# A change to a kernel

A Trainium2 kernel in Tile for eight cores. Each change is traced through the code before it is run; then its result is given, and at the end why.

## The inputs

From the reference program:

~~~python
D_MODEL = 1024
BATCH = 1
SEQ = 512
DEPTH = 2
CHUNK = 64
Q_BLOCK = 128
EPS = 1e-6
ML_HEADS = 4
ML_HD = 256
ML_W = ML_HEADS * ML_HD
ML_CONV = 4
GLA_HEADS = 4
GLA_DK = 64
GLA_DV = 128
GLA_WK = GLA_HEADS * GLA_DK
GLA_W = GLA_HEADS * GLA_DV
GLA_RANK = 16
GLA_TAU = 16.0
DSA_HEADS = 4
DSA_HD = 128
DSA_W = DSA_HEADS * DSA_HD
IDX_HEADS = 8
IDX_DIM = 64
TOPK_MAX = 256
REL_BUCKETS = 32
REL_MAX_DIST = 128
D_MIX = ML_W + GLA_W + DSA_W
COLUMN_LAYOUT = (
    ('ml_q', ML_W), ('ml_k', ML_W), ('ml_v', ML_W), ('ml_o', ML_W), ('ml_z', ML_W),
    ('ml_i', ML_HEADS), ('ml_f', ML_HEADS),
    ('gla_q', GLA_WK), ('gla_k', GLA_WK), ('gla_v', GLA_W), ('gla_a', GLA_RANK), ('gla_r', GLA_W),
    ('dsa_q', DSA_W), ('dsa_k', DSA_W), ('dsa_v', DSA_W), ('dsa_z', DSA_W),
    ('idx_q', IDX_HEADS * IDX_DIM), ('idx_k', IDX_DIM), ('idx_w', IDX_HEADS),
)
N_IN = sum(width for _, width in COLUMN_LAYOUT)
kernel_name = 'hybrid_mlstm_gla_dsa_block'
def setup_float32(seed: int = 0) -> dict:
    key = jax.random.key(0)
    ks = jax.random.split(key, 16)
    f32 = jnp.float32
    def nrm(k, shape, scale):
        return jax.random.normal(k, shape, f32) * scale
    x = nrm(ks[0], (BATCH, SEQ, D_MODEL), 1.0)
    norm_g = 1.0 + nrm(ks[1], (DEPTH, D_MODEL), 0.02)
    w_in = nrm(ks[2], (DEPTH, D_MODEL, N_IN), D_MODEL ** -0.5)
    ml_conv_w = nrm(ks[3], (DEPTH, ML_CONV, 2 * ML_W), ML_CONV ** -0.5)
    ml_conv_b = nrm(ks[4], (DEPTH, 2 * ML_W), 0.02)
    ml_b_i = nrm(ks[5], (DEPTH, ML_HEADS), 0.1)
    ml_b_f = jnp.linspace(3.0, 6.0, ML_HEADS, dtype=f32)[None, :] + nrm(ks[6], (DEPTH, ML_HEADS), 0.1)
    ml_norm_g = 1.0 + nrm(ks[7], (DEPTH, ML_W), 0.02)
    gla_w_a = nrm(ks[8], (DEPTH, GLA_RANK, GLA_WK), GLA_RANK ** -0.5)
    gla_b_a = nrm(ks[9], (DEPTH, GLA_WK), 0.02)
    gla_norm_g = 1.0 + nrm(ks[10], (DEPTH, GLA_W), 0.02)
    dsa_q_g = 1.0 + nrm(ks[11], (DEPTH, DSA_HD), 0.02)
    dsa_k_g = 1.0 + nrm(ks[12], (DEPTH, DSA_HD), 0.02)
    w_out = nrm(ks[13], (DEPTH, D_MIX, D_MODEL), D_MIX ** -0.5)
    rel_bias = nrm(ks[14], (REL_BUCKETS, DSA_HEADS), 0.2)
    return {'x': x, 'norm_g': norm_g, 'w_in': w_in, 'ml_conv_w': ml_conv_w, 'ml_conv_b': ml_conv_b,
            'ml_b_i': ml_b_i, 'ml_b_f': ml_b_f, 'ml_norm_g': ml_norm_g, 'gla_w_a': gla_w_a,
            'gla_b_a': gla_b_a, 'gla_norm_g': gla_norm_g, 'dsa_q_g': dsa_q_g, 'dsa_k_g': dsa_k_g,
            'w_out': w_out, 'rel_bias': rel_bias}
def setup_float32(seed=0):
    import zlib
    import numpy as np
    out = dict(_drawn_inputs(seed))
    spreads = {}
    factors = {'ml_conv_b': 7.647,
     'ml_b_i': 64.0,
     'ml_norm_g': 4.67,
     'gla_b_a': 8.0,
     'gla_norm_g': 7.009,
     'dsa_q_g': 8.0,
     'dsa_k_g': 8.0,
     'rel_bias': 19.316}
    for name, (base, spread) in spreads.items():
        noise = np.random.default_rng([zlib.crc32(name.encode()), seed]).standard_normal(out[name].shape)
        drawn = base * np.exp(spread * noise) if base else spread * noise
        out[name] = jnp.asarray(drawn.astype(out[name].dtype))
    for name, factor in factors.items():
        out[name] = (out[name] * factor).astype(out[name].dtype)
    return out
def setup_inputs():
    return {k: jnp.asarray(v).astype(jnp.bfloat16) for k, v in setup_float32(0).items()}
~~~

## The kernel

This version passes the check below. Parts that the changes do not touch are left out, as marked.

~~~python
import math
import numpy as np
import ml_dtypes
from concourse import mybir, bass
ACT = mybir.ActivationFunctionType
ALU = mybir.AluOpType
AX = mybir.AxisListType
bf = mybir.dt.bfloat16
f32 = mybir.dt.float32
EPS = 1e-6
G8 = [list(range(8))]
OFF = {}
_o = 0
for _n, _w in (
    ("ml_q", 1024), ("ml_k", 1024), ("ml_v", 1024), ("ml_o", 1024), ("ml_z", 1024), ("ml_i", 4), ("ml_f", 4),
    ("gla_q", 256), ("gla_k", 256), ("gla_v", 512), ("gla_a", 16), ("gla_r", 512),
    ("dsa_q", 512), ("dsa_k", 512), ("dsa_v", 512), ("dsa_z", 512), ("idx_q", 512), ("idx_k", 64), ("idx_w", 8),
):
    OFF[_n] = _o
    _o += _w
ML = dict(q=0, k=256, v=512, o=768, z=1024, i=1280, f=1281, dk=1282, dv=1410)
GD = dict(iq=0, ik=512, iw=576, gq=584, gk=648, gv=712, gr=840, ga=968, dq=984, dz=1496)
WCOLS = 2008
NR = 8
NEG = -1e30
BIGN = -1e18
def input_shard_spec():
    return {}
# ... lines 29 to 53 left out
def kernel(tc, ins, outs):
    nc = tc.nc
    V, S, P, T, SY = nc.vector, nc.scalar, nc.gpsimd, nc.tensor, nc.sync
    pid = nc.partition_id()
# ... lines 58 to 61 left out
    c_idf = nc.inline_tensor(np.eye(128, dtype=np.float32), name="c_idf")
# ... lines 63 to 71 left out
    c_io = nc.inline_tensor(np.concatenate([np.tile(np.arange(8.0), (128, 1)), np.where(r < 64, -1 / 16, 1 / 16)[:, None], np.where(r < 64, np.log(0.125), 0.0)[:, None]], 1).astype(np.float32), name="c_io")
    with tc.sbuf_pool(name="sb", bufs=1) as sp, tc.psum_pool(name="ps", bufs=1) as pp, tc.tile_pool(name="dr", bufs=1, space=bass.MemoryType.DRAM) as dp:
        def mm(shape=(128, 512)):
            return pp.tile(list(shape), f32, name="mm", tag="mm", bufs=4)
        def tp(shape=(128, 512)):
            return pp.tile(list(shape), bf, name="tp", tag="tp", bufs=2)
        def ac(shape=(128, 512)):
            return pp.tile(list(shape), f32, name="ac", tag="ac", bufs=2)
        def tpf(shape=(128, 512)):
            return pp.tile(list(shape), f32, name="tpf", tag="tp", bufs=2)
        pools = [sp]
        def st(shape, dt=f32, name=None, **kw):
            return pools[-1].tile(list(shape), dt, name=name, **kw)
        def keep(shape, dt=f32, name=None, **kw):
            return sp.tile(list(shape), dt, name=name, tag=name, **kw)
        def local(fn, nm, *a):
            with tc.sbuf_pool(name=nm, bufs=1, reuse_waits="tile") as q:
                pools.append(q)
                fn(*a)
                pools.pop()
        xs = st([128, 4, 1024], bf, "xs", tag="big")
        xv = ins["x"][0].rearrange("(n p) d -> p n d", p=128)
        idb = st([128, 128], bf, "idb")
        S.dma_start(out=idb[:], in_=c_idb[:, :])
# ... lines 96 to 104 left out
        rbs = st([32, 4], bf, "rbs")
        g0 = st([128, 8], bf, "g0")
        idf = st([128, 128], f32, "idf")
        S.dma_start(out=g0[:], in_=ins["norm_g"][0].rearrange("(k p) -> p k", p=128))
        S.dma_start(out=ohs[:], in_=c_oh[:, bass.ds(384 - hd * 128, 640)])
        S.dma_start(out=rbs[:], in_=ins["rel_bias"][:, :])
        trm = st([128, 256], f32, "trm")
        trif, mskf = trm[:, 0:128], trm[:, 128:256]
        onesf = st([128, 128], f32, "onesf")
        V.memset(onesf[:], 1.0)
        zerb = st([1, 128], bf, "zerb")
        P.memset(zerb[:], 0.0)
        onecol = st([128, 1], bf, "onecol")
# ... lines 118 to 120 left out
        W = [st([128, 8, WCOLS], bf, f"W{l}") for l in range(2)]
        wo = []
        ysA = st([128, 512], bf, "ysA")
        ysB = st([128, 512], bf, "ysB")
        kvs = st([128, 1024], bf, "kvs")
        P.memset(kvs[:], 0.0)
        scr = dp.tile([128 * 2560], bf, name="scr")
        g0f = st([128, 8], f32, "g0f")
        def warm_pe(k, ps=None):
            if ps is None:
                ps = mm()
            for _ in range(k):
                T.matmul(ps[:], lhsT=biasT[:, 0, 0:128], rhs=biasT[:, 0, :], start=True, stop=True)
        def rsq(out, in_, n):
            P.tensor_scalar(out, in_, 1.0 / n, EPS, ALU.mult, ALU.add)
            P.tensor_tensor(out=out, in0=out, in1=mhalf[: out.shape[0], : out.shape[1]], op=ALU.pow)
# ... lines 137 to 141 left out
        PE = mybir.EngineType.PE
        POOL = mybir.EngineType.Pool
        def rs_vec():
            V.tensor_scalar(hrs[:], rs[:], 0.5, None, ALU.mult)
            V.tensor_tensor(rs2[:], rs[:], rs[:], ALU.mult)
            V.tensor_scalar(rsh[:], rs2[:], 0.5, None, ALU.mult)
        def rs_small(l):
            if l == 1:
                V.tensor_reduce(ss[:], rxx_[1][:, :, :].rearrange("p r (a t) -> p t r a", a=2), AX.XY, ALU.add)
                rsq(rs[:], ss[:], 1024.0)
                rs_vec()
        def rs_bcast():
            r2 = st([128, 2, 4], bf, "rs_hl")
            rb = st([128, 2, 4, 128], bf, "rb_hl")
            V.tensor_copy(r2[:, 0, :], rs[:])
            V.tensor_tensor(r2[:, 1, :], rs[:], r2[:, 0, :], ALU.subtract)
            V.tensor_copy(rb[:], r2[:].unsqueeze(3).to_broadcast([128, 2, 4, 128]))
            return rb
        def rs_spread(ps, rb):
            for n in range(4):
                for a in range(2):
                    T.matmul(ps[:, n * 128:(n + 1) * 128], lhsT=rb[:, a, n, :], rhs=idb[:], start=a == 0, stop=a == 1)
        rb128 = st([32, 4, 128], bf, "rb128", tag="ob")
        bsb = st([128, 4, 640], bf, "bsb", tag="yB")
        ss = st([128, 4], f32, "ss")
        sqj = st([128, 1024], bf, "sqj", tag="yA")
        sqd = st([128, 1024], bf, "sqd", tag="tr")
        xg0 = st([128, 8, 512], bf, "xg0", tag="X")
        PRE = tc.manual_schedule(engines={PE, mybir.EngineType.DVE, mybir.EngineType.Activation})
        PRE.__enter__()
        wps = ac()
        warm_pe(5, wps)
        def sq(n):
            S.activation(sqj[:], xs[:, n, :], ACT.Square, accum_out=ss[:, n:n + 1])
        pts = [pp.tile([128, 2, 512], bf, name="xt", tag=tg, bufs=nb) for tg, nb in (("mm", 4),) * 4 + (("tp", 2),) * 2 + (("ac", 2),)]
        where = [(0, 0), (0, 1), (1, 0), (2, 0), (3, 0), (4, 0), (5, 0), (6, 0)]
# ... lines 178 to 185 left out
        V.tensor_copy(g0f[:], g0[:])
        V.scalar_tensor_tensor(sqd[:], xs[:, 2, :], 1.0, xs[:, 2, :], ALU.mult, ALU.mult, accum_out=ss[:, 2:3])
        sq(3)
        for k in range(8):
            if k in (2, 4, 6):
                S.activation(xg0[:, k, :], xt[k], ACT.Copy, scale=g0f[:, k:k + 1])
            else:
                V.tensor_scalar(xg0[:, k, :], xt[k], g0f[:, k:k + 1], None, ALU.mult)
        warm_pe(6, wps)
        rsq(rs[:], ss[:], 1024.0)
        rs_vec()
        PRE.__exit__(None, None, None)
        X = [xg0[:, k, :] for k in range(8)]
        Xall = xg0[:, :, :]
        def load(l, dst, src, n):
            wv = ins["w_in"][l].rearrange("(k p) c -> p k c", p=128)
            return W[l][:, :, dst:dst + n], wv[:, :, src]
        def ml_loads(l):
            def ld(nm):
                o, i = load(l, ML[nm], bass.ds(hd * 256 + OFF["ml_" + nm], 256), 256)
                SY.dma_start(out=o, in_=i)
            c = Ctx()
            for nm, col in (("dk", "dsa_k"), ("dv", "dsa_v")):
                o, i = load(l, ML[nm], bass.ds(hd * 128 + OFF[col], 128), 128)
                SY.dma_start(out=o, in_=i)
            c.cw = st([128, 4, 4], bf, f"cw{l}")
            c.cb = st([128, 4], bf, f"cb{l}")
            if l == 0:
                SY.dma_start(out=idf[:], in_=c_idf[:, :])
            for m in ("i", "f"):
                o, i = load(l, ML[m], bass.ds(hd + OFF["ml_" + m], 1), 1)
                SY.dma_start(out=o, in_=i)
            ld("z")
            for a in range(2):
                SY.dma_start(out=c.cb[:, 2 * a:2 * a + 2], in_=ins["ml_conv_b"][l][bass.ds(hd * 256 + a * 1024, 256)].rearrange("(d p) -> p d", p=128))
                for d in range(2):
                    SY.dma_start(out=c.cw[:, a * 2 + d, :], in_=ins["ml_conv_w"][l][:, bass.ds(hd * 256 + a * 1024 + d * 128, 128)].rearrange("j p -> p j"))
            c.bif = st([128, 2], bf, f"bif{l}")
            SY.dma_start(out=c.bif[:, 0:1], in_=ins["ml_b_i"][l:l + 1, bass.ds(hd, 1)].partition_broadcast(128))
            SY.dma_start(out=c.bif[:, 1:2], in_=ins["ml_b_f"][l:l + 1, bass.ds(hd, 1)].partition_broadcast(128))
            ld("k")
            ld("q")
            for nm in ("v", "o"):
                ld(nm)
            c.g = st([128, 2], bf, f"mlg{l}")
            SY.dma_start(out=c.g[:], in_=ins["ml_norm_g"][l][bass.ds(hd * 256, 256)].rearrange("(d p) -> p d", p=128))
            return c
        def gd_loads(l, c, part):
            def small(o, i):
                SY.dma_start(out=o, in_=i)
            def head(nm, col, n):
                o, i = load(l, GD[nm], bass.ds(hd * n + OFF[col], n), n)
                SY.dma_start(out=o, in_=i)
            if part == 0:
                c.wa = st([16, 128], bf, f"wa{l}")
                c.small = st([128, 4], bf, f"gsm{l}")
                c.ikk = sp.tile([128, 8, 128], bf, name=f"ikk{l}", tag="ikk")
                o, i = load(l, GD["ik"], slice(OFF["idx_k"], OFF["idx_k"] + 72), 72)
                if l == 1:
                    wv = ins["w_in"][l].rearrange("(k p) c -> p k c", p=128)[:, :, OFF["idx_k"]:OFF["idx_k"] + 64]
                    for a in range(2):
                        SY.dma_start(out=c.ikk[:, :, a * 64:(a + 1) * 64], in_=wv)
                SY.dma_start(out=o, in_=i)
                for a in range(2):
                    o, i = load(l, a * 256, slice(OFF["idx_q"] + a * 256, OFF["idx_q"] + a * 256 + 256), 256)
                    SY.dma_start(out=o, in_=i)
            elif part == 1:
                head("gv", "gla_v", 128)
                head("gr", "gla_r", 128)
                o, i = load(l, GD["ga"], slice(OFF["gla_a"], OFF["gla_a"] + 16), 16)
                SY.dma_start(out=o, in_=i)
            elif part == 2:
                for a in range(2):
                    small(c.wa[:, a * 64:(a + 1) * 64], ins["gla_w_a"][l][:, bass.ds(hd * 64, 64)])
                    small(c.small[a * 64:(a + 1) * 64, 0:1], ins["gla_b_a"][l][bass.ds(hd * 64, 64)].unsqueeze(1))
                head("gq", "gla_q", 64)
                head("gk", "gla_k", 64)
                small(c.small[:, 1:2], ins["gla_norm_g"][l][bass.ds(hd * 128, 128)].unsqueeze(1))
                small(c.small[:, 2:3], ins["dsa_q_g"][l].unsqueeze(1))
                small(c.small[:, 3:4], ins["dsa_k_g"][l].unsqueeze(1))
            else:
                nm = "q" if part == 3 else "z"
                o, i = load(l, GD["d" + nm], slice(OFF["dsa_" + nm], OFF["dsa_" + nm] + 512), 512)
                SY.dma_start(out=o, in_=i)
        def wo_loads(l):
            cs = bass.ds(pid * 128, 128)
            w = ins["w_out"][l]
            wo.append(st([128, 16, 128], bf, f"wo{l}", tag="wo"))
            for a in range(2):
                SY.dma_start(out=wo[l][:, 8 * a:8 * a + 8, :], in_=w[1024 * a:1024 * a + 1024, cs].rearrange("(k p) c -> p k c", p=128))
        def proj(c, w, ct):
            ps = mm()
            for k in range(8):
                T.matmul(ps[:], lhsT=w[:, k, ct * 128:(ct + 1) * 128], rhs=X[k], start=k == 0, stop=k == 7)
            pre = st([128, 515], bf, f"pre{ct}")
            V.memset(pre[:, 0:3], 0.0)
            V.tensor_tensor(pre[:, 3:515], ps[:], rbc[:], ALU.mult)
            c.pres[ct] = pre
        def ml1(l, c):
            w = W[l]
            c.pres = {}
            rs_small(l)
            rb = rs_bcast()
            c.zz = keep([128, 4, 256], f32, "zz")
            c.ifc = keep([128, 2, 4], f32, "ifc")
            c.dg = keep([128, 16, 128], bf, "dg")
            c.cwf = cwf = keep([128, 16], f32, "cwf")
            V.tensor_copy(cwf[:], c.cw[:].rearrange("p a j -> p (a j)"))
            kf = st([128, 4, 128], f32, "kf")
            ssk = st([128, 4], f32, "ssk")
            jk = st([128, 128], bf, "jk")
            for n in range(4):
                ps = mm((128, 256))
                for k in range(8):
                    T.matmul(ps[:], lhsT=X[k][:, n * 128:(n + 1) * 128], rhs=w[:, k, ML["dk"]:ML["dk"] + 256], start=k == 0, stop=k == 7)
                S.activation(jk[:], ps[:, 0:128], ACT.Square, scale=rs[:, n:n + 1], accum_out=ssk[:, n:n + 1])
                S.activation(kf[:, n, :], ps[:, 0:128], ACT.Copy, scale=rs[:, n:n + 1])
                V.tensor_scalar(kvs[:, 512 + n * 128:640 + n * 128], ps[:, 128:256], rs[:, n:n + 1], None, ALU.mult)
            rsq(ssk[:], ssk[:], 128.0)
            kn = st([128, 4, 128], bf, "kn")
            P.tensor_tensor(out=kn[:], in0=kf[:], in1=ssk[:].unsqueeze(2).to_broadcast([128, 4, 128]), op=ALU.mult)
            for a in (*range(8), *range(12, 16)):
                V.tensor_scalar(c.dg[:, a, :], idb[:], cwf[:, a:a + 1], None, ALU.mult)
            def pb_(n):
                pb = mm()
                for k in range(8):
                    T.matmul(pb[:, 0:258], lhsT=X[k][:, n * 128:(n + 1) * 128], rhs=w[:, k, 1024:1282], start=k == 0, stop=k == 7)
                V.tensor_scalar(c.ifc[:, :, n], pb[:, 256:258], rs[:, n:n + 1], None, ALU.mult)
                tz = st([128, 256], f32, "tz", tag="tz", bufs=2)
                S.activation(tz[:], pb[:, 0:256], ACT.Tanh, scale=hrs[:, n:n + 1])
                V.scalar_tensor_tensor(c.zz[:, n, :], tz[:], 1.0, pb[:, 0:256], ALU.add, ALU.mult)
            pr = ac()
            rs_spread(pr, rb)
            S.activation(rbc[:], pr[:], ACT.Copy)
            pb_(0)
            pb_(1)
            pb_(2)
            pt = tp()
            for n in range(4):
                T.transpose(pt[:, n * 128:(n + 1) * 128], kn[:, n, :], idb[:])
            S.activation(kvs[:, 0:512], pt[:], ACT.Copy)
            pb_(3)
        def ml2(l, c):
            w = W[l]
            cbf = keep([128, 4], f32, "cbf")
# ... lines 331 to 367 left out
            def pa_(n):
                pa = mm()
                for k in range(8):
                    T.matmul(pa[:], lhsT=X[k][:, n * 128:(n + 1) * 128], rhs=w[:, k, 512:1024], start=k == 0, stop=k == 7)
                S.activation(c.vt[:, n, 0:256], pa[:, 0:256], ACT.Copy, scale=rs[:, n:n + 1])
                S.activation(c.to[:, n, :], pa[:, 256:512], ACT.Tanh, scale=hrs[:, n:n + 1])
# ... lines 374 to 391 left out
            def gate1():
                lf = c.lf
                Fp = tpf((128, 4))
                T.matmul(Fp[:], lhsT=trif, rhs=lf[:, 0:4], start=True, stop=False)
                T.matmul(Fp[:], lhsT=onesf[:], rhs=lf[:, 4:8], start=False, stop=True)
                V.tensor_copy(Fs[:], Fp[:])
                V.tensor_tensor(a[:], li[:], Fs[:], ALU.subtract)
                V.tensor_copy(ab[:], a[:].unsqueeze(2).to_broadcast([128, 4, 128]))
# ... lines 400 to 440 left out
        def ml_e(c):
            c.E = []
            for i in range(4):
                n = 512 - 128 * i
                E = st([128, n], f32, f"E{i}", tag=f"E{i}")
# ... lines 446 to 450 left out
        def ml_qk(c, i):
            n = 512 - 128 * i
            ps = mm()
            for d in range(2):
                T.matmul(ps[:, 0:n], lhsT=c.qk[2 + d][:, i * 128:(i + 1) * 128], rhs=c.qk[d][:, i * 128:], start=d == 0, stop=d == 1)
            wt = st([128, n], bf, f"Wt{i}")
            V.scalar_tensor_tensor(wt[:], ps[:, 0:n], 1.0 / 64.0, c.E[i][:], ALU.mult, ALU.mult)
            c.Wt.append(wt)
        def ml3_init(c):
            c.w4 = st([128, 4, 256], f32, "w4", tag="w4")
            c.den = st([128, 4], f32, "den", tag="den")
            c.ssr = st([128, 4], f32, "ssr", tag="ssr")
            c.junk = st([128, 256], bf, "junk", tag="junk")
            c.t2 = st([128, 4], f32, "t2", tag="t2")
            c.yb = st([128, 4, 256], bf, "yb", tag="yb")
# ... lines 466 to 485 left out
        def ml_out(c, hf):
            yb, n = c.yb, 2 * hf
            ys = (ysA, ysB)[hf]
            pt = [pp.tile([128, 256], bf, name="yt", tag="mm", bufs=4) for _ in range(2)]
# ... lines 490 to 494 left out
        def gd1(l, c):
            w = W[l]
            c.xo = keep([128, 8, 128], bf, "xo")
            rs_small(l)
            ikk = c.ikk
            if l == 0:
                P.tensor_copy(ikk[:, :, 0:64], w[:, :, GD["ik"]:GD["ik"] + 64])
                V.tensor_copy(ikk[:, :, 64:128], w[:, :, GD["ik"]:GD["ik"] + 64])
            c.iqT = iqT = keep([128, 8, 128], bf, "iqT")
            P.memset(iqT[:], 0.0)
            V.tensor_copy(c.xo[:], Xall[:, :, bass.ds(hd * 128, 128)])
            c.ro = keep([128, 2], f32, "ro")
            V.tensor_copy(c.ro[:, 0:1], rs[:, bass.ds(hd, 1)])
            V.tensor_copy(c.ro[:, 1:2], hrs[:, bass.ds(hd, 1)])
            c.epr = epr = keep([128, 1], f32, "epr")
            V.tensor_scalar(epr[:], c.ro[:, 0:1], c.ro[:, 0:1], 1.0 / EPS, ALU.mult, ALU.mult)
            V.reciprocal(epr[:], epr[:])
            if l == 0:
                br = ac()
                for h in range(4):
                    ps = (tpf, tpf, ac, mm)[h]()
                    T.matmul(ps[:], lhsT=rb128[:, h, :], rhs=ohs[:, 0:512], start=True, stop=True)
                    S.activation(bsb[:, h, 0:512], ps[:], ACT.Copy)
                    T.matmul(br[:, h * 128:(h + 1) * 128], lhsT=rb128[:, h, :], rhs=ohs[:, 512:640], start=True, stop=True)
                S.activation(bsb[:, :, 512:640], br[:].rearrange("p (a b) -> p a b", a=4), ACT.Copy)
            ps = mm()
            for k in range(8):
                T.matmul(ps[:], lhsT=ikk[:, k, :], rhs=X[k], start=k == 0, stop=k == 7)
            c.ikT = ikT = keep([128, 512], bf, "ikT")
            V.tensor_copy(ikT[:], ps[:])
            pw = ac((128, 8))
            for k in range(8):
                T.matmul(pw[:], lhsT=c.xo[:, k, :], rhs=w[:, k, GD["iw"]:GD["iw"] + 8], start=k == 0, stop=k == 7)
            c.aiw = aiw = keep([128, 8], f32, "aiw")
            c.sgn = sgn = keep([128, 8], bf, "sgn")
            S.activation(aiw[:], pw[:], ACT.Abs)
            S.activation(sgn[:], pw[:], ACT.Sign)
        def bias_stores(part):
            if part == 0:
                SY.dma_start(out=scr[:].rearrange("(p f) -> p f", p=128), in_=bsb[:].rearrange("p a b -> p (a b)"))
                return
            skew = scr[127:127 + 128 * 2559].rearrange("(p f) -> p f", f=2559)
            for h in range(4):
                SY.dma_start(out=biasT[:, h, :], in_=skew[:, h * 640:h * 640 + 512])
        def bis(c, i, jf):
            s, cnt, xx, ux = c.s, c.cnt, c.xx, c.ux
            if i == 0:
                V.tensor_scalar(jf[:], s[:], 2.0 ** (NR - 1), 0.0, ALU.is_ge, ALU.add, accum_out=cnt[:, 0:1])
                V.tensor_scalar(xx[:, 1:2], cnt[:, 0:1], 127.5, 0.5, ALU.is_ge, ALU.add)
            else:
                V.scalar_tensor_tensor(jf[:], s[:], 2.0 ** (i - NR), xx[:, i:i + 1].to_broadcast([128, 512]), ALU.mult, ALU.is_ge, accum_out=cnt[:, i:i + 1])
                V.tensor_scalar(ux[:, i:i + 1], xx[:, i:i + 1], 2.0, 0.5 if i < NR - 1 else 1.0, ALU.mult, ALU.subtract)
                V.scalar_tensor_tensor(xx[:, i + 1:i + 2], cnt[:, i:i + 1], 127.5, ux[:, i:i + 1], ALU.is_ge, ALU.add)
        CUT = 6
        def gd2(l, c):
            w = W[l]
            iqT, ikT, aiw, sgn = c.iqT, c.ikT, c.aiw, c.sgn
            rb = rs_bcast()
            dsg = st([128, 8, 128], bf, "dsg")
            V.tensor_tensor(dsg[:], idb[:].unsqueeze(1).to_broadcast([128, 8, 128]), sgn[:].unsqueeze(2).to_broadcast([128, 8, 128]), ALU.mult)
            for q2 in range(2):
                ps = mm((128, 256))
                for q in range(2):
                    for k in range(8):
# ... lines 559 to 569 left out
            rhs_ = {}
            def score(h):
                ps = mm()
                T.matmul(ps[:], lhsT=iqT[:, h, :], rhs=ikT[:], start=True, stop=True)
                rh = st([128, 512], bf, "rh", tag="rh", bufs=4)
                if h % 2 == 0:
                    S.activation(rh[:], ps[:], ACT.Relu, scale=aiw[:, h:h + 1])
                else:
                    V.tensor_scalar(rh[:], ps[:], 0.0, aiw[:, h:h + 1], ALU.max, ALU.mult)
                rhs_[h] = rh
            at = st([128, 4, 16], bf, "at")
            score(0)
            score(1)
            pr = ac()
            rs_spread(pr, rb)
            radm = st([128, 512], f32, "radm")
            V.tensor_tensor(radm[:], pr[:], admT[:, 512:1024], ALU.mult)
            score(2)
            sc = ac()
            pga = tpf((128, 64))
            for h in range(8):
                T.matmul(sc[:], lhsT=dsg[:, h, :], rhs=rhs_[h][:], start=h == 0, stop=h == 7)
                if h + 3 < 8:
                    score(h + 3)
                if h == 4:
                    for n in range(4):
                        for k in range(8):
                            T.matmul(pga[:, n * 16:(n + 1) * 16], lhsT=X[k][:, n * 128:(n + 1) * 128], rhs=w[:, k, GD["ga"]:GD["ga"] + 16], start=k == 0, stop=k == 7)
                if h == 6:
                    for n in range(4):
                        S.activation(at[:, n, :], pga[:, n * 16:(n + 1) * 16], ACT.Copy, scale=rs[:, n:n + 1])
            sm = st([128, 512], f32, "sm")
            q = st([128, 8], f32, "qst")
            V.scalar_tensor_tensor(sm[:], sc[:], 1.0, radm[:], ALU.mult, ALU.mult, accum_out=q[:, 0:1])
            sn = st([128, 512], f32, "sn")
            P.tensor_tensor(out=sn[:], in0=sm[:], in1=admT[:, 0:512], op=ALU.add)
            V.tensor_scalar(q[:, 1:2], q[:, 0:1], rowc[:, 0:1], None, ALU.mult)
            c.jf = jf = keep([128, 512], bf, "jf")
            V.scalar_tensor_tensor(jf[:], sm[:], q[:, 1:2], zer[:].to_broadcast([128, 512]), ALU.add, ALU.max, accum_out=q[:, 2:3])
            V.tensor_scalar(q[:, 3:4], q[:, 1:2], 0.0, rowc[:, 1:2], ALU.max, ALU.mult)
            V.tensor_tensor(q[:, 4:5], q[:, 3:4], q[:, 2:3], ALU.subtract)
            c.s = s = keep([128, 512], f32, "sk")
            V.tensor_scalar(q[:, 6:7], q[:, 4:5], rowc[:, 3:4], 1e-12, ALU.mult, ALU.max)
            V.scalar_tensor_tensor(q[:, 5:6], q[:, 4:5], rowc[:, 2:3], q[:, 1:2], ALU.mult, ALU.add)
# ... lines 614 to 623 left out
            def vr(n):
                ps = (ac, ac, mm, tpf)[n]()
                for k in range(8):
                    T.matmul(ps[:, 0:256], lhsT=X[k][:, n * 128:(n + 1) * 128], rhs=w[:, k, GD["gv"]:GD["gv"] + 256], start=k == 0, stop=k == 7)
                return ps
            def vr_out(n, ps):
                S.activation(c.gv[:, n, :], ps[:, 0:128], ACT.Copy, scale=rs2[:, n:n + 1])
                S.activation(c.tr[:, n, :], ps[:, 128:256], ACT.Tanh, scale=hrs[:, n:n + 1])
                S.activation(c.rr[:, n, :], ps[:, 128:256], ACT.Copy)
# ... lines 633 to 639 left out
            def qkp(ks):
                for k in ks:
                    T.matmul(pq[:], lhsT=w[:, k, GD["gq"]:GD["gq"] + 128], rhs=X[k], start=k == 0, stop=k == 7)
            qkp(range(4))
            T.matmul(pg[:], lhsT=c.wa[:], rhs=aT[:], start=True, stop=True)
            qkp(range(4, 8))
            e1 = st([128, 512], f32, "e1")
            la = st([128, 512], f32, "la")
            S.activation(e1[:], pg[:], ACT.Abs, bias=smf[:, 0:1])
            S.activation(e1[:], e1[:], ACT.Exp, scale=-1.0)
            S.activation(la[:], pg[:], ACT.Relu, scale=-1.0, bias=nba[:])
            S.activation(e1[:], e1[:], ACT.Ln, bias=1.0)
            pqc = st([128, 4, 128], f32, "pqc")
            S.activation(pqc[:].rearrange("p a b -> p (a b)"), pq[:], ACT.Copy)
            pq_ = mm()
            for k in range(8):
                T.matmul(pq_[:], lhsT=c.xo[:, k, :], rhs=w[:, k, GD["dq"]:GD["dq"] + 512], start=k == 0, stop=k == 7)
            qss = st([128, 4], f32, "qss")
            jg = st([128, 128], bf, "jg")
# ... lines 659 to 664 left out
            B = st([128, 4, 128], f32, "B")
            V.tensor_tensor_scan(B[:].rearrange("p a b -> p (a b)"), la[:], e1[:], 0.0, ALU.add, ALU.add)
            D = st([128, 4, 128], f32, "D")
# ... lines 668 to 697 left out
        def gd3(l, c, kvr):
            w = W[l]
            s, uu, gv, rr, tr, smf, qkI, qkB, pe_ = c.s, c.uu, c.gv, c.rr, c.tr, c.smf, c.qkI, c.qkB, c.pe
            L = []
            def logits(h):
                ps = mm()
                L.append(ps)
                T.matmul(ps[:], lhsT=c.qT[:, h, :], rhs=kvr[:, h, 0:512], start=True, stop=False)
                T.matmul(ps[:], lhsT=idb[:], rhs=biasT[:, h, :], start=False, stop=False)
# ... lines 707 to 716 left out
            A = ac()
# ... lines 718 to 730 left out
            P.tensor_tensor(out=tr[:], in0=tr[:], in1=rr[:], op=ALU.mult)
            P.tensor_tensor(out=rr[:], in0=rr[:], in1=tr[:], op=ALU.add)
            jf = c.jf
            for i in range(CUT, NR):
                bis(c, i, jf)
            AT = st([128, 4, 128], bf, "AT")
            V.tensor_tensor(AT[:], A[:].rearrange("p (a b) -> p a b", a=4), trif.unsqueeze(1).to_broadcast([128, 4, 128]), ALU.mult)
            V.scalar_tensor_tensor(Sf[:, 1, :], Sf[:, 0, :], pe_[0:64, 1, 1:2], Sf[:, 1, :], ALU.mult, ALU.add)
            V.scalar_tensor_tensor(Sf[:, 2, :], Sf[:, 1, :], pe_[0:64, 1, 2:3], Sf[:, 2, :], ALU.mult, ALU.add)
            Sb = st([64, 3, 128], bf, "Sb")
            S.activation(Sb[:].rearrange("p a b -> p (a b)"), Sf[:].rearrange("p a b -> p (a b)"), ACT.Copy)
            zd = st([128, 512], f32, "zd")
            tzd = st([128, 512], f32, "tzd")
            S.activation(tzd[:], pz[:], ACT.Tanh, scale=c.ro[:, 1:2])
            cc8 = st([128, 4], f32, "cc8")
            ju = st([128, 512], f32, "ju")
            base = c.xx[:, NR:NR + 1]
            V.tensor_scalar(jf[:], s[:], base, 0.0, ALU.is_ge, ALU.add, accum_out=cc8[:, 0:1])
            V.scalar_tensor_tensor(ju[:], s[:], base, uu[:], ALU.is_ge, ALU.mult)
            V.tensor_scalar(cc8[:, 1:2], cc8[:, 0:1], 128.0, 0.0, ALU.subtract, ALU.max)
            m8 = st([128, 8], f32, "m8")
            V.max(m8[:], ju[:])
            V.tensor_scalar(cc8[:, 2:3], cc8[:, 1:2], 7.0, None, ALU.min)
            j8 = st([128, 8], f32, "j8")
            V.scalar_tensor_tensor(j8[:], io8[:, 0:8], cc8[:, 2:3], m8[:], ALU.is_equal, ALU.mult, accum_out=cc8[:, 3:4])
# ... lines 756 to 765 left out
            PT = [st([128, 512], bf, f"PT{h}") for h in range(4)]
# ... lines 767 to 778 left out
            def mx(h):
                V.tensor_reduce(nmx[:, h:h + 1], L[h][:], AX.X, ALU.max, negate=True)
            def ex(h):
                S.activation(Pm[h][:], L[h][:], ACT.Exp, bias=nmx[:, h:h + 1], accum_out=smx[:, h:h + 1])
            def trp(h):
                pts[h] = tp()
                for n in range(4):
                    T.transpose(pts[h][:, n * 128:(n + 1) * 128], Pm[h][:, n * 128:(n + 1) * 128], idb[:])
            def cpt(h):
                V.tensor_copy(PT[h][:], pts[h][:])
            def pv(h):
                for n in range(4):
                    T.matmul(po[:, h * 128:(h + 1) * 128], lhsT=PT[h][:, n * 128:(n + 1) * 128], rhs=kvr[:, h, 512 + n * 128:640 + n * 128], start=n == 0, stop=n == 3)
            def cfs(a, b):
                V.reciprocal(cf[:, a:b], smx[:, a:b])
                V.tensor_scalar(cf[:, a:b], cf[:, a:b], c.ro[:, 1:2], None, ALU.mult)
            def ydh(h):
                V.scalar_tensor_tensor(yd[:, h, :], po[:, h * 128:(h + 1) * 128], cf[:, h:h + 1], zd[:, h * 128:(h + 1) * 128], ALU.mult, ALU.mult)
            for h in range(4):
# ... lines 798 to 801 left out
            ptg = pp.tile([128, 512], bf, name="ptg", tag="mm", bufs=4)
            ptz = pp.tile([128, 512], bf, name="ptz", tag="mm", bufs=4)
            V.scalar_tensor_tensor(zd[:], tzd[:], 1.0, pz[:], ALU.add, ALU.mult)
            trp(0)
            cpt(0)
            for n in range(4):
                V.scalar_tensor_tensor(yg[:, n, :], o[:, n * 128:(n + 1) * 128], sso[:, n:n + 1], rr[:, n, :], ALU.mult, ALU.mult)
            trp(1)
            pv(0)
            cpt(1)
            for n in range(4):
                T.transpose(ptg[:, n * 128:(n + 1) * 128], yg[:, n, :], idb[:])
            S.activation(ysA[:], ptg[:], ACT.Copy, scale=smf[:, 1:2])
            trp(2)
            pv(1)
            cfs(0, 3)
            cpt(2)
            ydh(0)
            trp(3)
            pv(2)
            cpt(3)
            ydh(1)
            pv(3)
            ydh(2)
            cfs(3, 4)
            ydh(3)
            for h in range(4):
                T.transpose(ptz[:, h * 128:(h + 1) * 128], yd[:, h, :], idb[:])
            S.activation(ysB[:], ptz[:], ACT.Copy)
        admT = st([128, 1024], bf, "admT")
        rowc = st([128, 4], f32, "rowc")
        io8 = st([128, 10], f32, "io8")
        gown = st([128, 1], bf, "gown")
        gownf = st([128, 1], f32, "gownf")
        x1 = st([128, 512], f32, "x1")
        xsl = st([128, 4, 128], bf, "xsl")
        P.tensor_copy(xsl[:], xs[:, :, bass.ds(pid * 128, 128)])
        P.tensor_copy(rb128[:], rbs[:].unsqueeze(2).to_broadcast([32, 4, 128]))
        def gather(dst, src, body=None):
            with tc.collective(replica_groups=G8, shared_outs=[dst[:]], sems=1) as cc:
                inc = cc.remote_dma_broadcast_einops(dst[:], src, remote_sem=cc.sems[0], repeat="R p f -> S p R f")
                if body is not None:
                    body()
                cc.wait_inc(cc.sems[0], inc, acquire=[dst[:]])
        def const_loads():
            SY.dma_start(out=trm[:], in_=c_tri[:, :])
            SY.dma_start(out=admT[:], in_=c_adm[bass.ds(hd * 128, 128), :])
            SY.dma_start(out=rowc[:], in_=c_row[bass.ds(hd * 128, 128), :])
            SY.dma_start(out=io8[:], in_=c_io[:, :])
        gate = st([128, 2], bf, "gate")
        def after(dst):
            SY.dma_start(out=gate[0:1, 0:1], in_=dst[0:1, 0, 0:1])
        ctx = [[None, Ctx()], [None, Ctx()]]
        rxx_ = []
        region = tc.manual_schedule(engines={POOL, PE, mybir.EngineType.SP})
        region.__enter__()
        GE = {mybir.EngineType.DVE, mybir.EngineType.Activation}
        for l in range(2):
            c = ctx[l][1]
            with tc.If(pid < 4) as cond:
                if l == 0:
                    ctx[0][0] = ml_loads(0)
                    const_loads()
                local(ml1, f"ml1_{l}", l, ctx[l][0])
            with cond.Else():
                if l == 0:
                    gd_loads(0, c, 0)
                    SY.dma_start(out=idf[:], in_=c_idf[:, :])
                    const_loads()
                    gd_loads(0, c, 1)
                    gd_loads(0, c, 2)
                else:
                    after(rxx_[0])
                    gd_loads(1, c, 4)
                with tc.manual_schedule(engines=GE):
                    local(gd1, f"gd1_{l}", l, c)
            kvr = st([128, 8, 1024], bf, "kvr", tag="big")
            if l == 1:
                after(rxx_[0])
                wo_loads(1)
            def second():
                with tc.If(pid < 4) as cond:
                    if l == 0:
                        ctx[1][0] = ml_loads(1)
                    local(ml2, f"ml2_{l}", l, ctx[l][0])
                with cond.Else():
                    if l == 0:
                        gd_loads(0, c, 3)
                        bias_stores(0)
                        gd_loads(0, c, 4)
                        bias_stores(1)
                    with tc.manual_schedule(engines=GE):
                        local(gd2, f"gd2_{l}", l, c)
            gather(kvr, kvs[:], second)
            if l == 0:
                wo_loads(0)
                SY.dma_start(out=gown[:], in_=ins["norm_g"][1][bass.ds(pid * 128, 128)].unsqueeze(1))
            with tc.If(pid >= 4):
                if l == 0:
                    after(kvr)
                    for part in (0, 1, 2):
                        gd_loads(1, ctx[1][1], part)
                with tc.manual_schedule(engines=GE):
                    local(gd3, f"gd3_{l}", l, c, kvr)
            yA = st([128, 8, 512], bf, "yA", tag="yA")
            yB = st([128, 8, 512], bf, "yB", tag="yB")
            with tc.collective(replica_groups=G8, shared_outs=[yA[:], yB[:]], sems=2) as cc:
                pat_ = "R p f -> S p R f"
                ia = cc.remote_dma_broadcast_einops(yA[:], ysA[:], remote_sem=cc.sems[0], repeat=pat_)
                ib = cc.remote_dma_broadcast_einops(yB[:], ysB[:], remote_sem=cc.sems[1], repeat=pat_)
                cc.wait_inc(cc.sems[0], ia, acquire=[yA[:]])
                cc.wait_inc(cc.sems[1], ib, acquire=[yB[:]])
            if l == 0:
                V.tensor_copy(gownf[:], gown[:])
            warm_pe(7)
            if l == 0:
                with tc.If(pid >= 4):
                    after(yB)
                    gd_loads(1, ctx[1][1], 3)
                ps = mm()
                for h in range(4):
                    T.matmul(ps[:], lhsT=wo[0][:, 8 + h, :], rhs=yA[:, 4 + h, :], start=h == 0, stop=False)
                    for d in range(2):
                        T.matmul(ps[:, 0:256], lhsT=wo[0][:, 2 * h + d, :], rhs=yA[:, h, d * 256:(d + 1) * 256], start=False, stop=False)
# ... lines 926 to 947 left out
                with tc.collective(replica_groups=G8, shared_outs=[rxx[:], rss[:]], sems=2) as cc:
                    ia = cc.remote_dma_broadcast_einops(rxx[:], snd[:], remote_sem=cc.sems[0], repeat="R p f -> S p R f")
                    ib = cc.remote_dma_broadcast_einops(rss[:], sns[:], remote_sem=cc.sems[1], repeat="R p f -> S p R f")
                    cc.wait_inc(cc.sems[0], ia, acquire=[rxx[:]])
                    cc.wait_inc(cc.sems[1], ib, acquire=[rss[:]])
                rxx_.append(rxx)
                rxx_.append(rss)
                X = [rxx[:, k, :] for k in range(8)]
                Xall = rxx[:, :, :]
            else:
# ... lines 958 to 975 left out
                with tc.collective(replica_groups=G8, shared_outs=[fin[0][:], fin[1][:]], sems=2) as cc:
# ... lines 977 to 990 left out
                    for q in range(2):
                        cc.wait_inc(cc.sems[q], incs[q], acquire=[fin[q][:]])
                for q in range(2):
                    for n in (2 * q, 2 * q + 1):
# ... lines 995 to 1001 left out
~~~

## The check

Each version is built for the chip and then run in the instruction-level simulator with its race detector on. The run must end, and the outputs must be finite and agree with the reference within bounds. A version can fail by a data race, a semaphore race, a deadlock, NaN or inf, wrong values, a read of memory that it has not written, or a refusal by the build. The simulator fills memory that was never written with NaN and refuses most reads of bytes that still belong to an earlier tile. Tile gives a tile its slot at its first write; tiles of one tag take their slots in the order in which the code first writes them, while other ready work may be reordered; a deadlock over slots is found when the kernel is built.

## Change 1, to the kernel above

~~~diff
--- before.py
+++ after.py
@@ -82,8 +82,7 @@
         pools = [sp]
         def st(shape, dt=f32, name=None, **kw):
             return pools[-1].tile(list(shape), dt, name=name, **kw)
-        def keep(shape, dt=f32, name=None, **kw):
-            return sp.tile(list(shape), dt, name=name, tag=name, **kw)
+        keep = st
         def local(fn, nm, *a):
             with tc.sbuf_pool(name=nm, bufs=1, reuse_waits="tile") as q:
                 pools.append(q)
@@ -108,6 +107,9 @@
         S.dma_start(out=g0[:], in_=ins["norm_g"][0].rearrange("(k p) -> p k", p=128))
         S.dma_start(out=ohs[:], in_=c_oh[:, bass.ds(384 - hd * 128, 640)])
         S.dma_start(out=rbs[:], in_=ins["rel_bias"][:, :])
+        gown = st([128, 1], bf, "gown")
+        gownf = st([128, 1], f32, "gownf")
+        S.dma_start(out=gown[:], in_=ins["norm_g"][1][bass.ds(pid * 128, 128)].unsqueeze(1))
         trm = st([128, 256], f32, "trm")
         trif, mskf = trm[:, 0:128], trm[:, 128:256]
         onesf = st([128, 128], f32, "onesf")
@@ -162,10 +164,10 @@
                 for a in range(2):
                     T.matmul(ps[:, n * 128:(n + 1) * 128], lhsT=rb[:, a, n, :], rhs=idb[:], start=a == 0, stop=a == 1)
         rb128 = st([32, 4, 128], bf, "rb128", tag="ob")
-        bsb = st([128, 4, 640], bf, "bsb", tag="yB")
+        bsb = st([128, 4, 640], bf, "bsb")
         ss = st([128, 4], f32, "ss")
-        sqj = st([128, 1024], bf, "sqj", tag="yA")
-        sqd = st([128, 1024], bf, "sqd", tag="tr")
+        sqj = st([128, 1024], bf, "sqj", tag="snd")
+        sqd = st([128, 1024], bf, "sqd", tag="x1")
         xg0 = st([128, 8, 512], bf, "xg0", tag="X")
         PRE = tc.manual_schedule(engines={PE, mybir.EngineType.DVE, mybir.EngineType.Activation})
         PRE.__enter__()
@@ -194,6 +196,7 @@
         warm_pe(6, wps)
         rsq(rs[:], ss[:], 1024.0)
         rs_vec()
+        V.tensor_copy(gownf[:], gown[:])
         PRE.__exit__(None, None, None)
         X = [xg0[:, k, :] for k in range(8)]
         Xall = xg0[:, :, :]
@@ -270,9 +273,8 @@
         def wo_loads(l):
             cs = bass.ds(pid * 128, 128)
             w = ins["w_out"][l]
-            wo.append(st([128, 16, 128], bf, f"wo{l}", tag="wo"))
             for a in range(2):
-                SY.dma_start(out=wo[l][:, 8 * a:8 * a + 8, :], in_=w[1024 * a:1024 * a + 1024, cs].rearrange("(k p) c -> p k c", p=128))
+                SY.dma_start(out=wo[-1][:, 8 * a:8 * a + 8, :], in_=w[1024 * a:1024 * a + 1024, cs].rearrange("(k p) c -> p k c", p=128))
         def proj(c, w, ct):
             ps = mm()
             for k in range(8):
@@ -517,6 +519,7 @@
                     S.activation(bsb[:, h, 0:512], ps[:], ACT.Copy)
                     T.matmul(br[:, h * 128:(h + 1) * 128], lhsT=rb128[:, h, :], rhs=ohs[:, 512:640], start=True, stop=True)
                 S.activation(bsb[:, :, 512:640], br[:].rearrange("p (a b) -> p a b", a=4), ACT.Copy)
+            c.rb = rs_bcast()
             ps = mm()
             for k in range(8):
                 T.matmul(ps[:], lhsT=ikk[:, k, :], rhs=X[k], start=k == 0, stop=k == 7)
@@ -549,7 +552,6 @@
         def gd2(l, c):
             w = W[l]
             iqT, ikT, aiw, sgn = c.iqT, c.ikT, c.aiw, c.sgn
-            rb = rs_bcast()
             dsg = st([128, 8, 128], bf, "dsg")
             V.tensor_tensor(dsg[:], idb[:].unsqueeze(1).to_broadcast([128, 8, 128]), sgn[:].unsqueeze(2).to_broadcast([128, 8, 128]), ALU.mult)
             for q2 in range(2):
@@ -581,10 +583,10 @@
             score(0)
             score(1)
             pr = ac()
-            rs_spread(pr, rb)
+            rs_spread(pr, c.rb)
+            score(2)
             radm = st([128, 512], f32, "radm")
             V.tensor_tensor(radm[:], pr[:], admT[:, 512:1024], ALU.mult)
-            score(2)
             sc = ac()
             pga = tpf((128, 64))
             for h in range(8):
@@ -812,6 +814,9 @@
             for n in range(4):
                 T.transpose(ptg[:, n * 128:(n + 1) * 128], yg[:, n, :], idb[:])
             S.activation(ysA[:], ptg[:], ACT.Copy, scale=smf[:, 1:2])
+            c.fns = (trp, pv, cfs, cpt, ydh, yd, ptz)
+        def gd4(l, c, kvr):
+            trp, pv, cfs, cpt, ydh, yd, ptz = c.fns
             trp(2)
             pv(1)
             cfs(0, 3)
@@ -831,9 +836,7 @@
         admT = st([128, 1024], bf, "admT")
         rowc = st([128, 4], f32, "rowc")
         io8 = st([128, 10], f32, "io8")
-        gown = st([128, 1], bf, "gown")
-        gownf = st([128, 1], f32, "gownf")
-        x1 = st([128, 512], f32, "x1")
+        x1 = st([128, 512], f32, "x1", tag="x1")
         xsl = st([128, 4, 128], bf, "xsl")
         P.tensor_copy(xsl[:], xs[:, :, bass.ds(pid * 128, 128)])
         P.tensor_copy(rb128[:], rbs[:].unsqueeze(2).to_broadcast([32, 4, 128]))
@@ -858,61 +861,70 @@
         GE = {mybir.EngineType.DVE, mybir.EngineType.Activation}
         for l in range(2):
             c = ctx[l][1]
-            with tc.If(pid < 4) as cond:
-                if l == 0:
-                    ctx[0][0] = ml_loads(0)
-                    const_loads()
-                local(ml1, f"ml1_{l}", l, ctx[l][0])
-            with cond.Else():
-                if l == 0:
-                    gd_loads(0, c, 0)
-                    SY.dma_start(out=idf[:], in_=c_idf[:, :])
-                    const_loads()
-                    gd_loads(0, c, 1)
-                    gd_loads(0, c, 2)
-                else:
-                    after(rxx_[0])
-                    gd_loads(1, c, 4)
-                with tc.manual_schedule(engines=GE):
-                    local(gd1, f"gd1_{l}", l, c)
+            wo.append(st([128, 16, 128], bf, f"wo{l}", tag="wo"))
             kvr = st([128, 8, 1024], bf, "kvr", tag="big")
-            if l == 1:
-                after(rxx_[0])
-                wo_loads(1)
-            def second():
-                with tc.If(pid < 4) as cond:
+            yA = st([128, 8, 512], bf, "yA", tag="yA")
+            yB = st([128, 8, 512], bf, "yB", tag="yB")
+            with tc.collective(replica_groups=G8, shared_outs=[kvr[:], yA[:], yB[:]], sems=3) as cc:
+                def send(i):
+                    dst, src = ((kvr, kvs), (yA, ysA), (yB, ysB))[i]
+                    return cc.remote_dma_broadcast_einops(dst[:], src[:], remote_sem=cc.sems[i], repeat="R p f -> S p R f")
+                def recv(i):
+                    cc.wait_inc(cc.sems[i], incs[i], acquire=[(kvr, yA, yB)[i][:]])
+                incs = [0, 0, 0]
+                def ml_arm():
+                    m = ctx[l][0]
+                    ml1(l, m)
+                    incs[0] = send(0)
+                    ml2(l, m)
                     if l == 0:
+                        SY.dma_start(out=gate[0:1, 0:1], in_=m.pres[2][0:1, 0:1])
                         ctx[1][0] = ml_loads(1)
-                    local(ml2, f"ml2_{l}", l, ctx[l][0])
-                with cond.Else():
+                    else:
+                        after(rxx_[0])
+                    wo_loads(l)
+                    incs[1] = send(1)
+                    incs[2] = send(2)
+                    recv(0)
+                def gd_arm():
+                    gd1(l, c)
+                    incs[0] = send(0)
                     if l == 0:
                         gd_loads(0, c, 3)
                         bias_stores(0)
+                        bias_stores(1)
                         gd_loads(0, c, 4)
-                        bias_stores(1)
+                    gd2(l, c)
+                    recv(0)
+                    if l == 0:
+                        wo_loads(0)
+                        after(kvr)
+                        for part in (0, 1, 2):
+                            gd_loads(1, ctx[1][1], part)
+                    gd3(l, c, kvr)
+                    incs[1] = send(1)
+                    gd4(l, c, kvr)
+                    incs[2] = send(2)
+                with tc.If(pid < 4) as cond:
+                    if l == 0:
+                        ctx[0][0] = ml_loads(0)
+                        const_loads()
+                    local(ml_arm, f"ml_{l}")
+                with cond.Else():
+                    if l == 0:
+                        gd_loads(0, c, 0)
+                        SY.dma_start(out=idf[:], in_=c_idf[:, :])
+                        const_loads()
+                        gd_loads(0, c, 1)
+                        gd_loads(0, c, 2)
+                    else:
+                        after(rxx_[0])
+                        gd_loads(1, c, 4)
+                        wo_loads(1)
                     with tc.manual_schedule(engines=GE):
-                        local(gd2, f"gd2_{l}", l, c)
-            gather(kvr, kvs[:], second)
-            if l == 0:
-                wo_loads(0)
-                SY.dma_start(out=gown[:], in_=ins["norm_g"][1][bass.ds(pid * 128, 128)].unsqueeze(1))
-            with tc.If(pid >= 4):
-                if l == 0:
-                    after(kvr)
-                    for part in (0, 1, 2):
-                        gd_loads(1, ctx[1][1], part)
-                with tc.manual_schedule(engines=GE):
-                    local(gd3, f"gd3_{l}", l, c, kvr)
-            yA = st([128, 8, 512], bf, "yA", tag="yA")
-            yB = st([128, 8, 512], bf, "yB", tag="yB")
-            with tc.collective(replica_groups=G8, shared_outs=[yA[:], yB[:]], sems=2) as cc:
-                pat_ = "R p f -> S p R f"
-                ia = cc.remote_dma_broadcast_einops(yA[:], ysA[:], remote_sem=cc.sems[0], repeat=pat_)
-                ib = cc.remote_dma_broadcast_einops(yB[:], ysB[:], remote_sem=cc.sems[1], repeat=pat_)
-                cc.wait_inc(cc.sems[0], ia, acquire=[yA[:]])
-                cc.wait_inc(cc.sems[1], ib, acquire=[yB[:]])
-            if l == 0:
-                V.tensor_copy(gownf[:], gown[:])
+                        local(gd_arm, f"gd_{l}")
+                recv(1)
+                recv(2)
             warm_pe(7)
             if l == 0:
                 with tc.If(pid >= 4):
~~~

### Trace

1. The hunks in order.
 - `keep = st` moves kept tiles from `sp` to `pools[-1]`.
 - `gown`/`gownf` are declared early and loaded on the Activation queue.
 - `bsb` gets its own tag; `sqj` moves to tag "snd" and `sqd` to "x1".
 - `V.tensor_copy(gownf[:], gown[:])` moves into the preamble.
 - `wo_loads` writes `wo[-1]`; the append moves to the top of the layer loop.
 - `c.rb = rs_bcast()` moves into gd1, and `score(2)` moves ahead of `radm`.
 - gd3 is split into gd3 and gd4 through `c.fns`; `x1` gets tag "x1".
 - The layer body has one collective with three semaphores, and one `local` pool per arm (`ml_{l}`, `gd_{l}`).

2. `gown`. `S.dma_start(out=gown[:], ...)` is traced before `V.tensor_copy(gownf[:], gown[:])`, so a tracked wait covers the copy. Its source is an input, `norm_g[1]`, 128 elements from `pid*128`. The removed load and copy had the same operands. This closes.

3. Tags. `sqj` and `sqd` are 1024 bf16 = 2048 bytes per partition; `x1` is 512 fp32 = 2048 bytes. Both are square outputs, and no printed line reads them later. `x1` is first written after the preamble, so its slot passes on. The declaration of `snd` is among left-out lines. `bsb` costs 5120 bytes more in `sp`, while the kept tiles of both arms leave it; the full total cannot be formed.

4. `wo`. Trip l=0 appends wo0, so `wo[-1]` is wo0 in both arms; trip l=1 appends wo1 with the same tag and one slot. wo1 is first written by `wo_loads(1)`, traced after the layer-0 matmuls that read `wo[0]`. Each arm loads both halves, 8 blocks each. The moved append also keeps this tile in `sp`, outside the arm pools.

5. Semaphores. Does each core send and wait alike? The ML arm does send(0), send(1), send(2), recv(0); the GD arm does send(0), recv(0), send(1), send(2); both then do recv(1), recv(2). Semaphore i serves buffer i only. `incs` is a Python list that the Else arm overwrites; the shapes match, so its values match. The sends do not wait on a receive that needs them: kvr needs only ml1 and gd1. ML cores send yA and yB before recv(0), and GD cores need kvr alone before gd3. No cross-core cycle appears.

6. Sources of the sends. `kvs` is written in ml1 before send(0); on GD cores it holds the `P.memset` zeros. `ysA` on GD cores is written by `S.activation(ysA[:], ptg[:], ...)` at the end of gd3, ahead of send(1), and `ysB` at the end of gd4, ahead of send(2). The names gd4 unpacks, `trp, pv, cfs, cpt, ydh, yd, ptz`, are the seven packed.

7. PSUM for `score(2)`. It takes an "mm" slot out of four, and `pr` is in "ac". score(0), score(1), score(2) need three slots, each evacuated into `rh` with four buffers. `sc` takes the second "ac" slot. rh 0 to 3 fit; score(4) at h=1 waits for rh0, read at h=0. This closes.

8. Skew load. `bias_stores(1)` now follows `bias_stores(0)` directly on the SP queue. The Trainium skill's DMA page says that a DMA reading what an earlier one wrote needs a wait on its completion semaphore, since one queue does not order them. `scr` is a pool tile, so Tile tracks the write and read and emits that wait. This closes.

9. Lifetime of kept tiles. `c.iqT`, `c.xo`, `c.ro`, `c.jf` are written in gd1 or gd2 and read up to gd4, all inside one `local(gd_arm, ...)`. `c.dg`, `c.zz`, `c.cwf` stay inside `ml_arm`. `c.ikk` is explicitly `sp.tile(...)`. Those lifetimes close.

10. Which pool is on top when loads for layer 1 are traced? `local` does `pools.append(q); fn(*a); pools.pop()` and then leaves the `with`. In the ML arm at l=0, `ctx[1][0] = ml_loads(1)` now runs inside `fn`. ml_loads declares `c.cw = st([128, 4, 4], bf, f"cw{l}")`, then cb1, bif1 and mlg1 with `st`. `pools[-1]` is then pool ml_0, not `sp`. Before the change, `ml_loads(1)` stood in `second()` outside `local`, so these tiles went to `sp`.

11. The same in the GD arm. `for part in (0, 1, 2): gd_loads(1, ctx[1][1], part)` runs inside `gd_arm`; part 0 does `c.wa = st([16, 128], ...)` and `c.small = st([128, 4], ...)`. wa1 and gsm1 therefore belong to pool gd_0. Their DMAs land there in part 2.

12. When are they read? At l=1, after pool ml_0 or gd_0 has closed. ml1 reads `V.tensor_copy(cwf[:], c.cw[:]...)`; gd2 reads `lhsT=c.wa[:]`. No line reloads them at l=1: `ml_loads` is called there only for l == 0, and `gd_loads(1, c, 4)` loads only dz. The layer-1 reads thus go to tiles whose pool has given its space back.

13. Could the bytes survive anyway? Pools ml_1 and gd_1 open over released space and place zz (4096 bytes), dg (4096 bytes) and others. In the ML arm cw1 is declared after the tiles of ml1 and ml2, so with an identical layout it might lie beyond those of ml_1. In the GD arm wa1 and gsm1 are declared between gd2's and gd3's tiles, so gd3 tiles of gd_1 can take those bytes, possibly only after the reads. The ownership is over in any case: the simulator tracks which tile owns bytes. How the builder treats an access to a tile of a closed pool is not shown, so an early refusal or a slot cycle cannot be excluded.

14. Weighing. Collective, tags, `gown`, `wo` and gd4 close. One finding remains and touches all eight cores: cw1, cb1, bif1, mlg1, wa1, gsm1 outlive their pools. The first bad access would be in layer 1, such as `c.cw` in ml1 or `c.wa` in gd2. The likely failure is a read of bytes that no longer belong to the tile being read; a refusal at build is the next possibility, and a lucky layout leaves some chance of a pass.

Verdict before the run: it reads memory that it has not written, or goes out of bounds (chance of passing: 22 in 100).

### Result

The version deadlocked.

~~~text
concourse.bass_interp.DeadlockException: Deadlock detected!
Core 0, ins I-256, BassTileConditionalBlock from kernel.py::908 deadlocked waiting for instruction I-1593, InstTensorCopy from kernel.py::335 to complete in instruction I-256
Core 0, ins I-256, BassTileConditionalBlock from kernel.py::908 deadlocked waiting for instruction I-1974, InstTensorCopy from kernel.py::569 to complete in instruction I-256
Core 0, ins I-256, BassTileConditionalBlock from kernel.py::908 deadlocked waiting for instruction I-2103, InstMatmult from kernel.py::646 to complete in instruction I-256
Core 0, ins I-256, BassTileConditionalBlock from kernel.py::908 deadlocked waiting for instruction I-1591, InstTensorCopy from kernel.py::333 to complete in instruction I-256
Core 0, ins I-256, BassTileConditionalBlock from kernel.py::908 deadlocked waiting for instruction I-1453, InstTensorCopy from kernel.py::295 to complete in instruction I-256
Core 0, ins I-256, BassTileConditionalBlock from kernel.py::908 deadlocked waiting for instruction I-1595, InstTensorCopy from kernel.py::337 to complete in instruction I-256
Core 0, ins I-1341, InstRemoteWaitInc from kernel.py::873 deadlocked waiting for instruction I-737, InstRemoteDMABroadcastHostgenTriggerAnt from kernel.py::871 to complete in instruction I-1341
Core 0, ins I-1341, InstRemoteWaitInc from kernel.py::873 deadlocked waiting for instruction I-1300, InstRemoteDMABroadcastHostgenTriggerAnt from kernel.py::871 to complete in instruction I-1341
Core 0, ins I-1341, InstRemoteWaitInc from kernel.py::873 deadlocked waiting for instruction I-256, BassTileConditionalBlock from kernel.py::908 to start in instruc
~~~

## Trying a fix

Steps 10 to 12 found it. Block I-256 (line 908, layer 0) waits for copies at lines 295 and 333 to 337 and matmul 646, likely the layer-1 readers of cw1, wa1 and the others. The message is cut. Their tiles must belong to `sp`.

~~~diff
--- before.py
+++ after.py
@@ -212,6 +212,6 @@
                 o, i = load(l, ML[nm], bass.ds(hd * 128 + OFF[col], 128), 128)
                 SY.dma_start(out=o, in_=i)
-            c.cw = st([128, 4, 4], bf, f"cw{l}")
-            c.cb = st([128, 4], bf, f"cb{l}")
+            c.cw = sp.tile([128, 4, 4], bf, name=f"cw{l}", tag=f"cw{l}")
+            c.cb = sp.tile([128, 4], bf, name=f"cb{l}", tag=f"cb{l}")
             if l == 0:
                 SY.dma_start(out=idf[:], in_=c_idf[:, :])
@@ -224,5 +224,5 @@
                 for d in range(2):
                     SY.dma_start(out=c.cw[:, a * 2 + d, :], in_=ins["ml_conv_w"][l][:, bass.ds(hd * 256 + a * 1024 + d * 128, 128)].rearrange("j p -> p j"))
-            c.bif = st([128, 2], bf, f"bif{l}")
+            c.bif = sp.tile([128, 2], bf, name=f"bif{l}", tag=f"bif{l}")
             SY.dma_start(out=c.bif[:, 0:1], in_=ins["ml_b_i"][l:l + 1, bass.ds(hd, 1)].partition_broadcast(128))
             SY.dma_start(out=c.bif[:, 1:2], in_=ins["ml_b_f"][l:l + 1, bass.ds(hd, 1)].partition_broadcast(128))
@@ -231,5 +231,5 @@
             for nm in ("v", "o"):
                 ld(nm)
-            c.g = st([128, 2], bf, f"mlg{l}")
+            c.g = sp.tile([128, 2], bf, name=f"mlg{l}", tag=f"mlg{l}")
             SY.dma_start(out=c.g[:], in_=ins["ml_norm_g"][l][bass.ds(hd * 256, 256)].rearrange("(d p) -> p d", p=128))
             return c
@@ -241,6 +241,6 @@
                 SY.dma_start(out=o, in_=i)
             if part == 0:
-                c.wa = st([16, 128], bf, f"wa{l}")
-                c.small = st([128, 4], bf, f"gsm{l}")
+                c.wa = sp.tile([16, 128], bf, name=f"wa{l}", tag=f"wa{l}")
+                c.small = sp.tile([128, 4], bf, name=f"gsm{l}", tag=f"gsm{l}")
                 c.ikk = sp.tile([128, 8, 128], bf, name=f"ikk{l}", tag="ikk")
                 o, i = load(l, GD["ik"], slice(OFF["idx_k"], OFF["idx_k"] + 72), 72)
~~~

All six tiles of layer 1 then live in `sp`, as before the change, so closing pool ml_0 or gd_0 inside I-256 no longer waits for readers in layer 1. The tiles take about 300 bytes per partition there and leave the arm pools. The SBUF total and the left-out lines are unknown, and the merged collective, with its sends and receives inside the arms, has not yet run to the end, so a hidden second fault is the main risk. Chance of passing: 75 in 100.

The patched version passed the check.

The run confirms that the six tiles in `sp` remove the cycle and that the merged collective passes with them; the patched version was not run on a chip. The patch cures the fault and gives up no part of the change. "about 300 bytes" is 312 of data, 416 with 32-byte padding. Which tile each left-out reader takes was a guess, and no hunk was tested alone.

## Why change 1 failed

The rule: Tile gives each tile a release that depends on all the tile's accessors. The pools ml_0 and gd_0 close inside the layer-0 conditional block, so the pools' own releases, which wait for all users of their tiles, fall there. The layer-1 readers come after that block and need its loads, which closes the cycle. In the starting kernel `ml_loads(1)` and these `gd_loads` ran outside `local`, with `sp` on top.

On a chip. The build stops while the instructions are being ordered, so no program exists and nothing reaches a chip.

The trace in hindsight. Steps 10 to 12 found the right lines and all six tiles. Step 12 then went wrong: "tiles whose pool has given its space back". A release depends on every accessor, so the space cannot be given back before layer 1 reads it.

Step 13 followed with "Could the bytes survive anyway?" and a layout argument that has no bearing. Its sentence "The ownership is over in any case" is false for the same reason, and so is step 14's likely failure, a read of bytes that no longer belong to the tile. It left the "slot cycle" as an aside. Placing the pool's release inside the If and the readers of its tiles after it would have shown the cycle from the printed `local`, `ml_arm` and `gd_arm`.

Step 5 took its finding of no cross-core cycle from the order of sends and receives, as if `recv(0)` could hold up the sends after it. Here `wait_inc` only declares the count, and later accesses to the acquired buffer wait. The finding itself agrees with the passing run of the patched version.

To carry over. When loads are moved inside a function that runs with a scoped pool on top, check which pool each tile they declare falls into and where its last access stands. An access to such a tile makes a cycle at build if it comes after the conditional block that holds the pool's release and depends on work in that block, such as the load that fills the tile.
